# A change to a kernel

A Trainium2 kernel in raw Bass. Each change is traced through the code before it is run; then its result is given, and at the end why.

## The inputs

From the reference program:

~~~python
D_MODEL = 1024
BATCH = 1
SEQ = 1024
DEPTH = 2
N_MEM = 256
EPS = 1e-6
MLA_HEADS = 8
MLA_NOPE = 64
MLA_ROPE = 32
MLA_V = 64
MLA_Q_RANK = 256
MLA_KV_RANK = 128
ROPE_THETA = 10000.0
Q_BLOCK = 128
SSM_HEADS = 4
SSM_HEADDIM = 64
SSM_INNER = SSM_HEADS * SSM_HEADDIM
SSM_GROUPS = 2
SSM_STATE = 64
SSM_CONV = 4
SSM_CHUNK = 128
SSM_XBC = SSM_INNER + 2 * SSM_GROUPS * SSM_STATE
LRU_WIDTH = 256
LRU_BLOCKS = 4
LRU_BLOCK = LRU_WIDTH // LRU_BLOCKS
LRU_CONV = 4
LRU_C = 8.0
MEM_HEADS = 4
MEM_HEAD_DIM = D_MODEL // MEM_HEADS
D_FF = 4 * D_MODEL
MLA_OUT = MLA_HEADS * MLA_V
MIX_WIDTH = MLA_OUT + SSM_INNER + LRU_WIDTH
IN_SPLITS = (
    MLA_Q_RANK,
    MLA_KV_RANK,
    MLA_ROPE,
    SSM_INNER,
    SSM_INNER,
    SSM_GROUPS * SSM_STATE,
    SSM_GROUPS * SSM_STATE,
    SSM_HEADS,
    LRU_WIDTH,
    LRU_WIDTH,
)
D_IN_PROJ = sum(IN_SPLITS)
kernel_name = "hymba_mla_ssd_rglru_trunk"
~~~

The reference program's inputs, by name, type and shape:

~~~text
x: float32 [1, 1024, 1024]
mem: float32 [1, 256, 1024]
positions: int32 [1, 1024]
mix_norm_g: float32 [2, 1024]
w_in: float32 [2, 1024, 1700]
mla_q_norm_g: float32 [2, 256]
mla_kv_norm_g: float32 [2, 128]
mla_w_uq: float32 [2, 256, 768]
mla_w_ukv: float32 [2, 128, 1024]
mla_out_g: float32 [2, 512]
ssm_conv_w: float32 [2, 4, 512]
ssm_conv_b: float32 [2, 512]
ssm_dt_bias: float32 [2, 4]
ssm_a_log: float32 [2, 4]
ssm_d: float32 [2, 4]
ssm_norm_g: float32 [2, 256]
lru_conv_w: float32 [2, 4, 256]
lru_conv_b: float32 [2, 256]
lru_w_a: float32 [2, 4, 64, 64]
lru_b_a: float32 [2, 4, 64]
lru_w_i: float32 [2, 4, 64, 64]
lru_b_i: float32 [2, 4, 64]
lru_lambda: float32 [2, 256]
lru_out_g: float32 [2, 256]
w_out: float32 [2, 1024, 1024]
xattn_norm_g: float32 [2, 1024]
mem_norm_g: float32 [2, 1024]
w_mq: float32 [2, 1024, 1024]
w_mk: float32 [2, 1024, 1024]
w_mv: float32 [2, 1024, 1024]
w_mo: float32 [2, 1024, 1024]
mlp_norm_g: float32 [2, 1024]
w_mlp1: float32 [2, 1024, 4096]
w_mlp2: float32 [2, 4096, 1024]
final_norm_g: float32 [1024]
~~~

## The kernel

This version passes the check below. Parts that the changes do not touch are left out, as marked.

~~~python
from contextlib import ExitStack
import numpy as np
import concourse.bass as bass
from concourse import mybir
F32 = mybir.dt.float32
F32R = mybir.dt.float32r
I32 = mybir.dt.int32
BF16 = mybir.dt.bfloat16
ALU = mybir.AluOpType
ACT = mybir.ActivationFunctionType
AX = mybir.AxisListType
P = 128
DEPTH = 2
T = 1024
HT = 512
NBLK = T // P
# ... lines 17 to 20 left out
HEADS, NOPE, ROPE, DV = 8, 64, 32, 64
DQ = NOPE + ROPE
QR, KVR = 256, 128
SH, SP_, SN, SG = 4, 64, 64, 2
SI = SH * SP_
LW = 256
# ... lines 27 to 30 left out
TILE = 1024
# ... lines 32 to 34 left out
T_CQ, T_CKV, T_MISC, T_XR, T_GT, T_Z, T_XS, T_B, T_C = 0, 2, 3, 4, 6, 8, 10, 12, 13
N_IN = 14
N_TILES = N_IN + 5 * DC + NFB * 8
R_IN = 0
R_OUT = N_IN // 2
# ... lines 40 to 42 left out
U_IN, U_OUT = R_IN, R_OUT
# ... lines 44 to 95 left out
        self.eng, self.sem, self.n = eng, sem, 0
# ... lines 97 to 103 left out
def trunk(nc, xT, memT, posb, ropec, small, final_g, wt, wv, wh, lruw, outT):
    ctx = ExitStack()
    base = 16512
    K = 1024
    def at(name, offset, shape, dt=F32):
        return nc.alloc_sbuf_tensor_at(name, shape, dt, offset=base + offset, align_bytes=4)
    def sem(name):
        return ctx.enter_context(nc.semaphore(name))
    with ctx:
        A, B, RAW = 32 * K, 96 * K, 160 * K
        SPL = RAW + 8 * K
        G1 = SPL + 16 * K
        G2 = G1 + 12 * K
        CST = G2 + 8256
        x = at("x", 0, [P, DC, T])
        hA = at("hA", A, [P, 2, DC, T], F32R)
# ... lines 120 to 122 left out
        kT = [[at(f"kT{c}{h}", A + (16 + 8 * c + 4 * h) * K, [P, T]) for h in range(2)] for c in range(2)]
        y_mla = at("y_mla", A + 32 * K, [P, 4, T])
        v_tok = at("v_tok", A + 48 * K, [P, NBLK, HEADS * DV])
        z_s = at("z_s", B, [P, 2, T])
        xbc = at("xbc", B + 8 * K, [P, 4, T])
        xs_s, b_s, c_s = xbc[:, 0:2, :], xbc[:, 2, :], xbc[:, 3, :]
        xr_s = at("xr_s", B + 24 * K, [P, 2, T])
        gt_s = at("gt_s", B + 32 * K, [P, 2, T])
        cq_s = at("cq_s", B + 40 * K, [P, 2, T])
        ckv_s = at("ckv_s", B + 48 * K, [P, T])
        prob = at("prob", B + 24 * K, [P, 2, T])
        wv_s = at("wv_s", B + 52 * K, [P, HEADS * DV])
# ... lines 135 to 141 stand in the diff
        xv = at("xv", B + 40 * K, [P, 2, D])
        memg = at("memg", B + 48 * K, [P, 2, DC, NMEM], F32R)
        xpT = at("xpT", B + 48 * K, [P, 8, HT])
# ... lines 145 to 152 left out
        ss = at("ss", G1, [P, T])
        rs = at("rs", G1 + 4 * K, [P, T])
        sq = at("sq", G1 + 8 * K, [P, T])
        aU = at("aU", G1, [P, SH, P])
        EL = at("EL", G1 + 2 * K, [P, SH, P])
        EA = at("EA", G1 + 4 * K, [P, SH, P])
        xd = at("xd", G1 + 6 * K, [P, SH, SP_])
        xdd = at("xdd", G1 + 7 * K, [P, SH, SP_])
        sw = at("sw", G1 + 8 * K, [P, SG, 2, P])
# ... lines 162 to 169 stand in the diff
        tri_le = at("tri_le", CST + 512, [P, P])
        tri_gt = at("tri_gt", CST + 1024, [P, P])
        root3 = at("root3", CST + 1536, [P, 3 * NBLK])
        rcol3 = at("rcol3", CST + 1632, [P, 3 * NBLK])
        state = at("state", CST + 2048, [P, 2, SP_])
        sm = at("sm", CST + 2560, [P, NSM])
        o = CST + 2560 + 4 * NSM
        dtt = at("dtt", o, [P, NBLK, SH])
        att = at("att", o + 128, [P, NBLK, SH])
        ones = at("ones", o + 256, [P, 1])
        c8 = at("c8", o + 260, [P, 2, 2])
        root = at("root", o + 276, [P, 8])
        rcol = at("rcol", o + 308, [P, 8])
# ... lines 183 to 186 left out
        aneg = at("aneg", o + 468, [P, SH])
        spt = at("spt", o + 484, [P, 2, 2])
        epsc = at("epsc", o + 500, [P, 1])
# ... lines 190 to 192 left out
        ps = ctx.enter_context(nc.psum_tensor("ps", [P, 8, HT], F32))
        def banks(b, n=2):
            return ps[:, b:b + n, :].rearrange("p b t -> p (b t)")
        rope_d = nc.dram_tensor("rope_tables", [P, T], F32, kind="Internal").ap()
        memn_d = nc.dram_tensor("memory_normed", [P, DC, NMEM], F32, kind="Internal").ap()
        ld_m, ld_p, ld_x, cst, pv, pa, pm, pst, p_sum, p_mm = (
# ... lines 199 to 286 left out
        ld_small, ld_wv, ld_lru, ld_rope, ld_mem = (
# ... lines 288 to 290 left out
        raw_free = [sem(f"raw_free{i}") for i in range(2)]
        w_ready = [sem(f"w_ready{i}") for i in range(2)]
        t_ready = [sem(f"t_ready{i}") for i in range(2)]
        t_free = [sem(f"t_free{i}") for i in range(2)]
        chv, cha = sem("chain_v"), sem("chain_a")
        h_hi, h_lo = sem("h_hi"), sem("h_lo")
        sum_ready, col_ready, root_ready, rcol_ready, bc_ready, bc_done = (
            sem(n) for n in ("sum_ready", "col_ready", "root_ready", "rcol_ready", "bc_ready", "bc_done"))
        sq_ready, sq_used = sem("sq_ready"), sem("sq_used")
        sp_a, sp_v = sem("softplus_a"), sem("softplus_v")
        act_done = sem("act_done")
        conv_done = sem("conv_done")
        gate_ps, gate_done, lru_a, lru_v, lru_xr = (sem(n) for n in ("gate_ps", "gate_done", "lru_a", "lru_v", "lru_xr"))
# ... lines 304 to 310 stand in the diff
        m_aU, m_cz, m_ce, m_sw, m_xd, m_st, m_z = (
            sem(n) for n in ("m_aU", "m_cz", "m_ce", "m_sw", "m_xd", "m_st", "m_z"))
        mix_sum, mix_col, mix_root, mix_rcol, mix_bc, mix_n, mix_hi, mix_lo = (
            sem(n) for n in ("mix_sum", "mix_col", "mix_root", "mix_rcol", "mix_bc", "mix_n", "mix_hi", "mix_lo"))
        mg_v, mg_hi, mg_lo = sem("mg_v"), sem("mg_hi"), sem("mg_lo")
        x_done, xq_done, xk_done, mv_done = (sem(n) for n in ("x_done", "xq_done", "xk_done", "mv_done"))
        xs_ps, xs_max, xs_exp, xp_n, xpt_ps, xpt_sb, xo_ps, xo_hi, xo_lo = (
            sem(n) for n in ("xs_ps", "xs_max", "xs_exp", "xp_n", "xpt_ps", "xpt_sb", "xo_ps", "xo_hi", "xo_lo"))
        hm_t, hm_sq, hm_hi, hm_lo, hm_used = (sem(n) for n in ("hm_t", "hm_sq", "hm_hi", "hm_lo", "hm_used"))
        last_sem = sem("layer_last")
        SCALE = 1.0 / float(np.sqrt(DQ))
        XSCALE = 1.0 / float(np.sqrt(XD))
        N_MIX, N_CQ, N_CKV, N_LRU, N_XA, N_MLP = range(6)
        def g(name, i=0, n=1):
            return sm[:, SM[name] + i:SM[name] + i + n]
# ... lines 326 to 328 left out
        with nc.Fori(0, DEPTH) as layer:
            with nc.Block() as block:
                @block.sync
                def _(sp):
                    sp.dma_start(sm[:, :], small[layer, :, :]).then_inc(ld_small, 16)
                    def load_pair(i, tile):
                        for s in range(2):
                            sp.wait_ge(raw_free[s], i + 1)
                            sp.dma_start(raw[:, s, :], wt[layer, tile + s, :, :]).then_inc(raw_ready[s], 16)
# ... lines 338 to 343 stand in the diff
                        pair_w = wh[layer, 2 * c:2 * c + 2, :, :].rearrange("h p c -> p h c")
                        sp.dma_start(wh_s[c % 2][:, 0:4 * P].rearrange("p (h c) -> p h c", h=2),
                                     pair_w[:, :, 0:2 * P]).then_inc(ld_wh[c % 2], 16)
# ... lines 347 to 357 stand in the diff
                                sp.wait_ge(t_ready[s], R_OUT)
                        elif c == 2:
                            sp.wait_ge(ip_ps, 6)
                        else:
                            sp.wait_ge(side_ps, SIDE_NO["K", 3] + 1)
                        load_heads(c)
                    sp.wait_ge(o_ps, 2 * PAIRS * 2)
                    load_pair(R_OUT, 2 * R_OUT)
                    sp.wait_ge(mix_col, 1)
                    sp.dma_start(mem_s[:, :, :], memn_d).then_inc(ld_mem, 16)
# ... lines 368 to 375 left out
                def _(pool):
# ... lines 377 to 414 left out
                    def gate_z(h):
                        pool.wait_ge(m_st, h + 1)
                        cols = slice(h * P, (h + 1) * P)
                        pool.tensor_tensor(z_s[:, :, cols], z_s[:, :, cols], xs_s[:, :, cols], ALU.mult).then_inc(m_z, 1)
                    def y_square(hf):
                        c, cols = hf // 2, slice((hf % 2) * HT, (hf % 2 + 1) * HT)
                        pool.wait_ge(y_done, hf + 1)
                        if hf < 2:
                            pool.tensor_tensor(acc[:, cols], y_mla[:, c, cols], y_mla[:, c, cols], ALU.mult).then_inc(y_acc, 1)
                            return
                        pool.wait_ge(y_acc, hf)
                        pool.tensor_tensor(ysq[:, :], y_mla[:, c, cols], y_mla[:, c, cols], ALU.mult).then_inc(y_sq, 1)
                        pool.wait_ge(y_sq, hf - 1)
                        pool.tensor_tensor(acc[:, cols], acc[:, cols], ysq[:, :], ALU.add).then_inc(y_acc, 1)
                    for s in range(2):
# ... lines 430 to 439 stand in the diff
                            y_square(2 * c - 1)
                        if c < PAIRS - 1:
                            rope_add(2 * c + 2)
# ... lines 443 to 476 left out
                def _(pe):
                    def tile3(s, buf, rhs, nk=DC, col=0, width=TILE // DC, cols=T, hooks=None, order=None, part_of=None):
                        w_hi = wsp[:, s, 0, :].rearrange("p (k m) -> p k m", m=width)
                        w_lo = wsp[:, s, 1, :].rearrange("p (k m) -> p k m", m=width)
                        n = min(cols, HT)
                        last = None
                        for at_k, k in list(enumerate(order or range(nk)))[part_of or slice(None)]:
                            if hooks:
                                hooks(at_k)
                            for w, part in ((w_hi, 0), (w_hi, 1), (w_lo, 0)):
                                for half in range(cols // n):
                                    last = pe.matmul(ps[:, 2 * buf + half, 0:n], w[:, k, col:col + P],
                                                     rhs(part, k, half * n, n),
                                                     start=(at_k == 0 and w is w_hi and part == 0),
                                                     stop=(at_k == nk - 1 and w is w_lo))
                        return last
                    def pair(r, u, rhs, cols=T, hooks=None, order=None):
                        for s in range(2):
                            pe.wait_ge(w_ready[s], r * 2 + 2)
                            pe.wait_ge(t_free[s], u + 1)
# ... lines 497 to 514 stand in the diff
                            pe.wait_ge(bc_done, N_CKV + 1)
                            pe.wait_ge(ld_lru, 16)
                        for gate in range(2):
                            if ch:
                                pe.wait_ge(gate_done, gate + 1)
                            for half in range(2):
                                last = pe.matmul(ps[:, 4 + 2 * gate + half, :], lw_s[:, gate, ch, :],
                                                 xr_s[:, ch, half * HT:(half + 1) * HT], start=True, stop=True)
                            last.then_inc(gate_ps, 1)
# ... lines 524 to 555 stand in the diff
                            last = pe.matmul(ps[:, bank, :], w[:, k, :], cq_s[:, k, half * HT:(half + 1) * HT],
                                             start=(k == 0), stop=(k == 1))
                        return last
# ... lines 559 to 571 stand in the diff
                            pe.wait_ge(side_a, act_reads(no - 1))
                            pe.wait_ge(side_v, dve_reads(no - 1))
                        aUf = aU[:, :, :].rearrange("p h t -> p (h t)")
                        if kind == "Q":
                            pe.wait_ge(ld_wh[(i // 4) % 2], (i // 8) * 32 + 32)
                            project_q(i // 2, i % 2, 7).then_inc(side_ps, 1)
                        elif kind == "K":
                            project_k(i // 2, i % 2, 7).then_inc(side_ps, 1)
# ... lines 580 to 617 left out
                    def scores(n):
                        c, i, hh = unit(n)
                        q, k = qT[c % 2][hh], kT[c % 2][hh]
                        for j in range(0, i + 1, 4):
                            w = min(4, i + 1 - j) * P
                            dst = ps[:, 2 * (n % 2) + j // 4, 0:w]
# ... lines 624 to 641 left out
                    def outputs(g):
# ... lines 643 to 646 left out
                        for j in range(2 * part + 2):
                            skip = P if j == 2 * part + 1 else 0
                            for hh in range(2):
                                h = 2 * c + hh
                                last = pe.matmul(ps[hh * DV:(hh + 1) * DV, 6, (part % 2) * 2 * P + skip:(part % 2 + 1) * 2 * P],
                                                 v_tok[:, j, h * DV:(h + 1) * DV], probT[hh][:, j, skip:2 * P],
                                                 start=(j == 0), stop=(j == 2 * part + 1))
                        last.then_inc(o_ps, 1)
# ... lines 655 to 663 stand in the diff
                            pe.wait_ge(q_rope, 2 * c + 2)
                    qk_ready(0)
# ... lines 666 to 806 left out
                    with pe.Fori(0, NFB) as b:
# ... lines 808 to 812 left out
                        for j in range(4):
                            s = j % 2
                            pe.wait_ge(w_ready[s], (b * 4 + 2 + j // 2 + R_MLP) * 2 + 2)
                            if j == 0:
# ... lines 817 to 820 left out
                                for m in range(2):
                                    tile3(s, m, of(hm), nk=4, col=m * P, width=2 * P, part_of=slice(3, 4),
                                          hooks=hidden_ready if m == 0 else None).then_inc(t_ready[m], 1)
                                continue
                            for m in range(2):
                                pe.wait_ge(t_free[m], b * 6 + 2 + j + U_MLP + 1)
                                tile3(s, m, of(hm), nk=4, col=m * P, width=2 * P).then_inc(t_ready[m], 1)
                        pe.sem_inc(hm_used, 1)
                @block.scalar
                def _(act):
                    link = Chain(act, cha)
                    def softplus_a(i, v, e, l):
                        act.wait_ge(sp_v, 2 * i + 1)
# ... lines 834 to 861 stand in the diff
                    def lru_act(ch):
                        for gate in range(2):
                            act.wait_ge(gate_ps, 2 * ch + gate + 1)
                            if gate == 0 and ch:
                                act.wait_ge(lru_v, 2 * ch)
                            act.activation(lr[:, gate, :], banks(4 + 2 * gate), ACT.Sigmoid,
                                           bias=g(("b_a", "b_i")[gate], ch)).then_inc(gate_done, 1)
                        act.wait_ge(gate_done, 2 * ch + 2)
# ... lines 870 to 891 stand in the diff
                            ins = act.activation(kT[c % 2][hh][0:NOPE, cols], ps[hh * NOPE:(hh + 1) * NOPE, bank, :], ACT.Copy)
                            if hh or done is ip_a:
                                ins.then_inc(done, 1)
                    def keep_q(head, half, bank, done):
                        cols = slice(half * HT, (half + 1) * HT)
                        act.activation(qT[(head // 2) % 2][head % 2][0:NOPE, cols], ps[0:NOPE, bank, :], ACT.Copy,
                                       scale=SCALE).then_inc(done, 1)
# ... lines 899 to 910 stand in the diff
                        if n >= 2:
                            act.wait_ge(pt_ps, chunks_before(n - 1))
                        act.activation(prob[:, n % 2, 0:w], banks(2 * (n % 2))[:, 0:w], ACT.Exp,
                                       bias=stat(nmx, n), accum_out=stat(esum, n)).then_inc(s_exp, 1)
# ... lines 915 to 934 left out
                    def keep_probs_T(n):
                        i, hh = unit(n)[1:]
# ... lines 937 to 962 left out
                    act.activation(root3[:, 0:2 * NBLK], ps[:, 7, 0:2 * NBLK], ACT.Sqrt, bias=epsc[:, 0:1],
                                   scale=1.0 / (SI // SG))
                    act.activation(root3[:, 2 * NBLK:], ps[:, 7, 2 * NBLK:3 * NBLK], ACT.Sqrt, bias=epsc[:, 0:1],
                                   scale=1.0 / (HEADS * DV)).then_inc(mix_root, 1)
# ... lines 967 to 972 left out
                    def residual_act(i, u, hdst, gain, done):
                        for s in range(2):
                            m = i * 2 + s
                            act.wait_ge(t_free[s], i + u + 2)
                            act.activation(hdst[:, 0, m, :],
                                           x[:, m, :], ACT.Copy,
                                           scale=g(gain, m)).then_inc(h_hi, 1)
# ... lines 980 to 1033 left out
                def _(dve):
                    link = Chain(dve, chv)
                    for s in range(2):
                        dve.sem_inc(t_free[s], 1)
                    dve.sem_inc(hm_used, 1)
                    def softplus_v(i, out, v, e, l):
                        dve.wait_ge(sp_a, i + 1)
                        n = out.shape[-1]
                        u, w = (sq[:, 128:128 + n], sq[:, 192:192 + n])
                        link(dve.tensor_scalar(u, e, 1.0, None, ALU.add))
                        link(dve.tensor_scalar(w, u, -1.0, None, ALU.add))
                        link(dve.tensor_tensor(w, e, w, ALU.subtract))
                        link(dve.reciprocal(u, u))
                        link(dve.tensor_tensor(w, w, u, ALU.mult))
# ... lines 1048 to 1056 stand in the diff
                        dve.scalar_tensor_tensor(hA[:, 1, k, :], x[:, k, :], g("mix_g", k),
                                                 hA[:, 0, k, :].bitcast(F32), ALU.mult, ALU.subtract).then_inc(h_lo, 1)
# ... lines 1059 to 1065 stand in the diff
                    dve.sem_inc(sp_v, 1)
                    softplus_v(0, c8[:, 0, :], spt[:, 0, :], spt[:, 1, :], c8[:, 0, :])
                    link(dve.tensor_scalar(c8[:, 0, :], c8[:, 0, :], 8.0, None, ALU.mult))
                    link(dve.tensor_scalar(c8[:, 1, :], c8[:, 0, :], -1.0, None, ALU.mult))
                    dve.sem_inc(sp_v, 1)
                    dve.tensor_scalar(aneg[:, :], aneg[:, :], -1.0, None, ALU.mult)
# ... lines 1072 to 1081 stand in the diff
                        link(dve.tensor_scalar(out, stage[:, 3:3 + T], w[3], b, ALU.mult, ALU.add))
                        for k in (2, 1, 0):
                            ins = dve.scalar_tensor_tensor(out, stage[:, k:k + T], w[k], out, ALU.mult, ALU.add)
                            if k:
# ... lines 1086 to 1122 stand in the diff
                        link(dve.tensor_tensor(i_, i_, d_, ALU.mult))
                        link(dve.tensor_tensor_scan(d_, a_, i_, 0.0, ALU.mult, ALU.add))
                        dve.wait_ge(act_done, ch + 1)
                        link(dve.tensor_tensor(gt_s[:, ch, :], gt_s[:, ch, :], d_, ALU.mult))
                        dve.sem_inc(lru_v, 1)
                    lru_dve(0)
                    for ch in range(2):
                        take(T_Z + ch, z_s[:, ch, :])
                    lru_dve(1)
                    link(dve.tensor_tensor(sq[:, :], gt_s[:, 0, :], gt_s[:, 0, :], ALU.mult))
# ... lines 1133 to 1176 stand in the diff
                        dve.tensor_reduce(stat(nmx, n), banks(2 * (n % 2))[:, 0:w], AX.X, ALU.max, negate=True).then_inc(s_max, 1)
                    def recip_sums(hf):
                        dve.wait_ge(s_exp, 8 * hf + 8)
                        dve.reciprocal(rinv[:, :, :], esum[:, :, 4 * (hf % 2):4 * (hf % 2) + 4]).then_inc(r_inv, 1)
                    def keep_y(hf):
                        cols = slice((hf % 2) * HT, (hf % 2 + 1) * HT)
                        dve.wait_ge(o_ps, 2 * hf + 2)
                        dve.wait_ge(side_a, act_reads(SIDE_NO["RB", hf]))
                        dve.tensor_tensor(y_mla[:, hf // 2, cols], ps[:, 6, :], rbs[:, :], ALU.mult).then_inc(y_done, 1)
                    def side_dve(kind, h):
# ... lines 1187 to 1207 left out
                        else:
# ... lines 1209 to 1215 left out
                            for gr in range(SG):
                                cols = slice(h * P, (h + 1) * P)
                                ins = dve.scalar_tensor_tensor(xs_s[:, gr, cols], xs_s[:, gr, cols], g("d_skip", gr),
                                                               ps[:, 7, gr * P:(gr + 1) * P], ALU.mult, ALU.add)
                            ins.then_inc(m_st, 1)
                            dve.wait_ge(m_st, h + 1)
# ... lines 1222 to 1228 stand in the diff
                            link.restart()
                        if n + 1 < UNITS:
                            row_max(n + 1)
                        if n and n % NBLK == 0:
# ... lines 1233 to 1476 left out
~~~

## The check

Each version is built for the chip and then run in the instruction-level simulator with its race detector on. The run must end, and the outputs must be finite and agree with the reference within bounds. A version can fail by a data race, a semaphore race, a deadlock, NaN or inf, wrong values, a read of memory that it has not written, or a refusal by the build. The simulator fills memory that was never written with NaN and refuses most reads of bytes that still belong to an earlier tile.

## Change 1, to the kernel above

~~~diff
--- before.py
+++ after.py
@@ -135,7 +135,6 @@
         ysq = at("ysq", B + 52 * K, [P, HT])
         wh0 = at("wh0", B + 54 * K, [P, 2 * WH])
         q_tmp = at("q_tmp", B + 54 * K + 2560, [P, T])
-        rbs = at("rbs", B + 58 * K + 2560, [P, HT])
         lr = at("lr", B + 8 * K, [P, 4, T])
         xq = at("xq", B, [P, DC, T])
         xk = at("xk", B + 32 * K, [P, DC, NMEM])
@@ -162,8 +161,9 @@
         ce = at("ce", G1 + 10 * K, [P, SG, 2, P])
         stage = at("stage", G2, [P, T + 8])
         lw_s = at("lw_s", G2 + 4160, [P, 2, 2, P])
-        cs = at("cs", G2, [P, T])
-        acc = at("acc", G2 + 4 * K, [P, T])
+        cs = [at("cs0", G2 + 6208, [P, HT]), at("cs1", B + 60 * K + 512, [P, HT])]
+        acc = at("acc", G2, [P, T])
+        rbs = at("rbs", G2 + 4160, [P, HT])
         mem_s = at("mem_s", G2, [P, DC, NMEM])
         xprob = at("xprob", G2, [P, 2, XH, NMEM])
         ident = at("ident", CST, [P, P])
@@ -304,7 +304,7 @@
         dt_ps, prep = sem("dt_ps"), sem("prep")
         v_ps, v_done = sem("v_ps"), sem("v_done")
         ip_ps, ip_a, ip_v = sem("first_qk_ps"), sem("first_qk_act"), sem("first_qk_dve")
-        q_rope, k_rope = sem("q_rope"), sem("k_rope")
+        q_rope, k_rope, k_rot = sem("q_rope"), sem("k_rope"), sem("k_rot")
         side_ps, side_a, side_v = sem("side_ps"), sem("side_act"), sem("side_dve")
         s_ps, s_max, s_exp, pt_ps, pt_sb, o_ps = (sem(n) for n in ("s_ps", "s_max", "s_exp", "pt_ps", "pt_sb", "o_ps"))
         r_inv, y_done, y_sq, y_acc = sem("r_inv"), sem("y_done"), sem("y_sq"), sem("y_acc")
@@ -338,6 +338,11 @@
                     load_pair(0, 0)
                     sp.dma_start(lw_s[:, :, :, :], lruw[layer, :, :, :, :]).then_inc(ld_lru, 16)
                     sp.dma_start(wv_s[:, :], wv[layer, :, :]).then_inc(ld_wv, 16)
+                    sp.wait_ge(pst, 32)
+                    for half in range(2):
+                        tokens = slice(half * HT, (half + 1) * HT)
+                        sp.dma_start(cs[half][NOPE:DQ, :], rope_d[0:ROPE, tokens]).then_inc(ld_rope, 16)
+                        sp.dma_start(cs[half][DQ:P, :], rope_d[DQ:P, tokens]).then_inc(ld_rope, 16)
                     with sp.Fori(1, R_OUT) as i:
                         load_pair(i, 2 * i)
                     def load_heads(c):
@@ -347,11 +352,6 @@
                         sp.dma_start(wh_s[c % 2][:, 4 * P:2 * WH].rearrange("p (h c) -> p h c", h=2),
                                      pair_w[:, :, 2 * P:WH]).then_inc(ld_wh[c % 2], 16)
                     load_heads(0)
-                    sp.wait_ge(conv_done, 6)
-                    sp.wait_ge(gate_done, 4)
-                    sp.wait_ge(pst, 32)
-                    sp.dma_start(cs[NOPE:DQ, :], rope_d[0:ROPE, :]).then_inc(ld_rope, 16)
-                    sp.dma_start(cs[DQ:P, :], rope_d[DQ:P, :]).then_inc(ld_rope, 16)
                     for c in range(1, PAIRS):
                         if c == 1:
                             for s in range(2):
@@ -430,10 +430,11 @@
                         pool.wait_ge(t_ready[s], R_OUT)
                     pool.memset(cz[:, :, :], 0.0).then_inc(m_cz, 1)
                     pool.wait_ge(m_cz, 1)
-                    pool.wait_ge(prep, 2)
-                    pool.wait_ge(act_done, 8)
                     rope_add(0)
                     rope_add(1)
+                    pool.wait_ge(prep, 1)
+                    pool.wait_ge(k_rope, 4)
+                    pool.wait_ge(act_done, 8)
                     ssd_inputs(0)
                     for c in range(PAIRS):
                         if c:
@@ -497,18 +498,22 @@
                             tile3(s, s, rhs, cols=cols, hooks=hooks if s == 0 else None, order=order).then_inc(t_ready[s], 1)
                     def of(h):
                         return lambda part, k, c, n: h[:, part, k, c:c + n]
-                    def stats(i, src):
+                    def sum_cols(i, src, cell=0):
                         pe.wait_ge(sum_ready, i + 1)
-                        if i:
-                            pe.wait_ge(bc_done, i)
                         for b in range(NBLK):
-                            last = pe.matmul(ps[:, 7, b:b + 1], src[:, b * P:(b + 1) * P], ones[:, 0:1], start=True, stop=True)
+                            last = pe.matmul(ps[:, 7, cell + b:cell + b + 1], src[:, b * P:(b + 1) * P], ones[:, 0:1],
+                                             start=True, stop=True)
                         last.then_inc(col_ready, 1)
+                    def spread(i, bank=4, cols=rcol):
                         pe.wait_ge(rcol_ready, i + 1)
                         for b in range(NBLK):
-                            last = pe.matmul(ps[:, 4 + b // 4, (b % 4) * P:(b % 4 + 1) * P],
-                                             rcol[:, b:b + 1].to_broadcast([P, P]), ident[:, :], start=True, stop=True)
+                            last = pe.matmul(ps[:, bank + b // 4, (b % 4) * P:(b % 4 + 1) * P],
+                                             cols[:, b:b + 1].to_broadcast([P, P]), ident[:, :], start=True, stop=True)
                         last.then_inc(bc_ready, 1)
+                    def stats(i, src):
+                        pe.wait_ge(bc_done, i)
+                        sum_cols(i, src)
+                        spread(i)
                     def lru_gates(ch):
                         pe.wait_ge(lru_xr, ch + 1)
                         if ch == 0:
@@ -524,32 +529,47 @@
                     def chunk_ready(k):
                         pe.wait_ge(h_hi, k + 1)
                         pe.wait_ge(h_lo, k + 1)
+                    def halves(n, buf, between, free=None):
+                        s, u = n % 2, n // 2
+                        pe.wait_ge(w_ready[s], u * 2 + 2)
+                        if buf < 2:
+                            pe.wait_ge(t_free[s], u + 1)
+                        tile3(s, buf, of(hA), part_of=slice(0, 4))
+                        between()
+                        tile3(s, buf, of(hA), part_of=slice(4, 8)).then_inc(t_ready[s], 1)
+                    def whole(n):
+                        s, u = n % 2, n // 2
+                        pe.wait_ge(w_ready[s], u * 2 + 2)
+                        pe.wait_ge(t_free[s], u + 1)
+                        tile3(s, s, of(hA)).then_inc(t_ready[s], 1)
                     pair(0, U_IN, of(hA), hooks=chunk_ready)
-                    stats(N_MIX, ss)
-                    with pe.Fori(1, 3) as i:
-                        pair(i, i, of(hA))
-                    stats(N_CQ, sq)
-                    stats(N_CKV, lr[:, 1, :])
-                    pair(3, 3, of(hA))
+                    sum_cols(N_MIX, ss)
+                    halves(T_CKV, 2, lambda: spread(N_MIX, bank=6))
+                    whole(T_MISC)
+                    whole(T_XR)
+                    whole(T_XR + 1)
+                    whole(T_GT)
+                    pe.wait_ge(bc_done, N_MIX + 1)
+                    sum_cols(N_CQ, sq)
+                    sum_cols(N_CKV, lr[:, 1, :], cell=NBLK)
+                    def spread_ranks():
+                        spread(N_CQ)
+                        spread(N_CKV, bank=6, cols=rcol3)
+                    pe.wait_ge(t_free[0], T_CKV // 2 + 2)
+                    halves(T_GT + 1, 1, spread_ranks)
                     lru_gates(0)
-                    pair(4, 4, of(hA))
+                    whole(T_Z)
+                    whole(T_Z + 1)
                     lru_gates(1)
-                    pair(5, 5, of(hA))
+                    whole(T_XS)
+                    whole(T_XS + 1)
                     pe.wait_ge(gate_done, 4)
                     for b in range(NBLK):
                         last = pe.transpose(ps[:, 6, b * 32:(b + 1) * 32], ss[0:32, b * P:(b + 1) * P], ident[0:32, 0:32])
                     last.then_inc(dt_ps, 1)
-                    stats(N_LRU, sq)
-                    pair(6, 6, of(hA))
-                    pe.wait_ge(prep, 1)
-                    pe.wait_ge(ld_wv, 16)
-                    pe.wait_ge(t_free[0], U_OUT + 1)
-                    pe.wait_ge(t_free[1], U_OUT + 1)
-                    for b in range(NBLK):
-                        if b == 6:
-                            pe.wait_ge(sp_v, 3)
-                        pe.matmul(ps[:, b, :], ckv_s[:, b * P:(b + 1) * P], wv_s[:, :],
-                                  start=True, stop=True).then_inc(v_ps, 1)
+                    sum_cols(N_LRU, sq)
+                    halves(T_B, 0, lambda: spread(N_LRU))
+                    whole(T_C)
                     def project_q(head, half, bank):
                         w = wh_s[(head // 2) % 2][:, (head % 2) * 2 * P:(head % 2 + 1) * 2 * P].rearrange("p (k c) -> p k c", k=2)
                         for k in range(2):
@@ -559,13 +579,26 @@
                     def project_k(c, half, bank):
                         return pe.matmul(ps[:, bank, :], wh_s[c % 2][:, 4 * P:2 * WH], ckv_s[:, half * HT:(half + 1) * HT],
                                          start=True, stop=True)
+                    pe.wait_ge(prep, 1)
                     pe.wait_ge(ld_wh[0], 32)
                     for n in range(6):
-                        pe.wait_ge(v_done, n + 1)
                         if n < 2:
-                            project_k(0, n, n).then_inc(ip_ps, 1)
-                        else:
-                            project_q((n - 2) // 2, n % 2, n).then_inc(ip_ps, 1)
+                            project_k(0, n, 4 + n).then_inc(ip_ps, 1)
+                            continue
+                        if n == 2:
+                            pe.wait_ge(sp_v, 3)
+                        elif n == 4:
+                            pe.wait_ge(t_free[0], U_OUT + 1)
+                        project_q((n - 2) // 2, n % 2, (4 + n) % 8).then_inc(ip_ps, 1)
+                    pe.wait_ge(ld_wv, 16)
+                    pe.wait_ge(t_free[1], U_OUT + 1)
+                    for b in range(NBLK):
+                        if b >= 2:
+                            pe.wait_ge(ip_a, (2, 4, 5, 6, 7, 8)[b - 2])
+                        if b >= 4:
+                            pe.wait_ge(ip_v, b - 3)
+                        pe.matmul(ps[:, (b + 2) % 8, :], ckv_s[:, b * P:(b + 1) * P], wv_s[:, :],
+                                  start=True, stop=True).then_inc(v_ps, 1)
                     def side(kind, i):
                         no = SIDE_NO[kind, i]
                         if no:
@@ -655,9 +688,10 @@
                     def qk_ready(n):
                         c = unit(n)[0]
                         if n == 0:
-                            pe.wait_ge(ip_a, 8)
-                            pe.wait_ge(ip_v, 4)
+                            pe.wait_ge(v_done, NBLK)
                             pe.wait_ge(k_rope, 4)
+                            pe.wait_ge(q_rope, 1)
+                        elif n == 1:
                             pe.wait_ge(q_rope, 2)
                         elif n % (2 * NBLK) == 0:
                             pe.wait_ge(side_a, act_reads(SIDE_NO["K", 2 * c + 1]))
@@ -834,28 +868,27 @@
                         link(act.activation(e, v, ACT.Abs))
                         link(act.activation(e, e, ACT.Exp, scale=-1.0))
                         act.activation(l, e, ACT.Ln, bias=ones[:, 0:1]).then_inc(sp_a, 1)
-                    def root_of(i, width):
+                    def root_of(i, width, out=root[:, :], cell=0):
                         act.wait_ge(col_ready, i + 1)
-                        act.activation(root[:, :], ps[:, 7, 0:8], ACT.Sqrt, bias=epsc[:, 0:1], scale=1.0 / width)\
+                        act.activation(out, ps[:, 7, cell:cell + NBLK], ACT.Sqrt, bias=epsc[:, 0:1], scale=1.0 / width)\
                             .then_inc(root_ready, 1)
-                    def keep_rstd(i):
+                    def keep_rstd(i, bank=4):
                         act.wait_ge(bc_ready, i + 1)
-                        act.activation(rs[:, :], banks(4), ACT.Copy).then_inc(bc_done, 1)
+                        act.activation(rs[:, :], banks(bank), ACT.Copy).then_inc(bc_done, 1)
                     act.wait_ge(ld_small, 16)
                     act.wait_ge(ld_x, 16)
                     for k in range(DC):
                         act.activation(hA[:, 0, k, :], x[:, k, :], ACT.Copy, scale=g("mix_g", k)).then_inc(h_hi, 1)
                     for k in range(DC):
-                        if k >= 1:
-                            act.wait_ge(sq_used, k)
-                        act.activation(sq[:, :], x[:, k, :], ACT.Square).then_inc(sq_ready, 1)
+                        if k >= 2:
+                            act.wait_ge(sq_used, k - 1)
+                        act.activation((sq, rs)[k % 2][:, :], x[:, k, :], ACT.Square).then_inc(sq_ready, 1)
                     link(act.activation(aneg[:, :], g("a_log", 0, SH), ACT.Exp))
                     softplus_a(0, spt[:, 0, :], spt[:, 1, :], c8[:, 0, :])
                     root_of(N_MIX, D)
-                    keep_rstd(N_MIX)
+                    keep_rstd(N_MIX, bank=6)
                     root_of(N_CQ, QR)
-                    root_of(N_CKV, KVR)
-                    act.wait_ge(pst, 32)
+                    root_of(N_CKV, KVR, out=root3[:, 0:NBLK], cell=NBLK)
                     for ch in range(2):
                         act.wait_ge(t_free[ch], 3 + 2)
                         act.activation(gt_s[:, ch, :], gt_s[:, ch, :], ACT.Gelu_apprx_tanh).then_inc(act_done, 1)
@@ -870,22 +903,21 @@
                         link(act.activation(lr[:, 2, :], lr[:, 0, :], ACT.Exp, scale=c8[:, 1, ch:ch + 1]))
                         act.activation(lr[:, 0, :], lr[:, 0, :], ACT.Tanh, scale=c8[:, 0, ch:ch + 1]).then_inc(lru_a, 1)
                         act.wait_ge(lru_v, 2 * ch + 1)
-                        act.activation(lr[:, 3, :], lr[:, 3, :], ACT.Sqrt, scale=2.0).then_inc(lru_a, 1)
+                        act.activation(lr[:, 3, :], lr[:, 3, :], ACT.Sqrt).then_inc(lru_a, 1)
                     lru_act(0)
                     for ch in range(2):
                         act.wait_ge(t_free[ch], 4 + 2)
                         act.activation(z_s[:, ch, :], z_s[:, ch, :], ACT.Silu).then_inc(act_done, 1)
                     lru_act(1)
-                    for j, dst in enumerate((xs_s[:, 0, :], xs_s[:, 1, :], b_s[:, :], c_s[:, :])):
-                        if j == 0:
-                            root_of(N_LRU, LW)
-                        elif j == 1:
-                            softplus_a(1, sq[:, 0:32], sq[:, 32:64], sq[:, 64:96])
+                    def smooth(j):
+                        dst = (xs_s[:, 0, :], xs_s[:, 1, :], b_s[:, :], c_s[:, :])[j]
                         act.wait_ge(conv_done, 3 + j)
                         act.activation(dst, dst, ACT.Silu).then_inc(act_done, 1)
-                    for b in range(NBLK):
-                        act.wait_ge(v_ps, b + 1)
-                        act.activation(v_tok[:, b, :], ps[:, b, :], ACT.Copy).then_inc(v_done, 1)
+                    root_of(N_LRU, LW)
+                    smooth(0)
+                    softplus_a(1, sq[:, 0:32], sq[:, 32:64], sq[:, 64:96])
+                    smooth(1)
+                    smooth(2)
                     def keep_k(c, half, bank, done):
                         cols = slice(half * HT, (half + 1) * HT)
                         for hh in range(2):
@@ -899,12 +931,17 @@
                     for n in range(6):
                         act.wait_ge(ip_ps, n + 1)
                         if n < 2:
-                            keep_k(0, n, n, ip_a)
+                            keep_k(0, n, 4 + n, ip_a)
                         else:
-                            keep_q((n - 2) // 2, n % 2, n, ip_a)
-                    act.wait_ge(prep, 2)
-                    for c, hh in ((0, 1), (1, 0), (1, 1)):
-                        act.activation(kT[c][hh][NOPE:DQ, :], kT[0][0][NOPE:DQ, :], ACT.Copy).then_inc(k_rope, 1)
+                            keep_q((n - 2) // 2, n % 2, (4 + n) % 8, ip_a)
+                        if n == 1:
+                            act.wait_ge(k_rot, 1)
+                            for hh in range(2):
+                                act.activation(kT[0][hh][NOPE:DQ, :], ss[NOPE:DQ, :], ACT.Copy).then_inc(k_rope, 1)
+                    smooth(3)
+                    for b in range(NBLK):
+                        act.wait_ge(v_ps, b + 1)
+                        act.activation(v_tok[:, b, :], ps[:, (b + 2) % 8, :], ACT.Copy).then_inc(v_done, 1)
                     def probs(n):
                         w = (unit(n)[1] + 1) * P
                         act.wait_ge(s_max, n + 1)
@@ -1048,9 +1085,9 @@
                         link(dve.tensor_tensor(w, w, l, ALU.add))
                         link(dve.scalar_tensor_tensor(out, v, 0.0, w, ALU.max, ALU.add))
                         return out
-                    def rcol_of(i):
+                    def rcol_of(i, out=rcol[:, :], of=root[:, :]):
                         dve.wait_ge(root_ready, i + 1)
-                        dve.reciprocal(rcol[:, :], root[:, :]).then_inc(rcol_ready, 1)
+                        dve.reciprocal(out, of).then_inc(rcol_ready, 1)
                     dve.wait_ge(ld_small, 16)
                     for k in range(DC):
                         dve.wait_ge(h_hi, k + 1)
@@ -1059,7 +1096,7 @@
                     link(dve.memset(ss[:, :], 0.0))
                     for k in range(DC):
                         dve.wait_ge(sq_ready, k + 1)
-                        dve.tensor_tensor(ss[:, :], ss[:, :], sq[:, :], ALU.add).then_inc(sq_used, 1)
+                        dve.tensor_tensor(ss[:, :], ss[:, :], (sq, rs)[k % 2][:, :], ALU.add).then_inc(sq_used, 1)
                         dve.wait_ge(sq_used, k + 1)
                     dve.sem_inc(sum_ready, 1)
                     link(dve.tensor_scalar(spt[:, 0, :], g("lam", 0, 2), -1.0, None, ALU.mult))
@@ -1072,10 +1109,11 @@
                     link(dve.memset(stage[:, 0:3], 0.0))
                     rcol_of(N_MIX)
                     dve.wait_ge(bc_done, N_MIX + 1)
-                    def take(t, out):
+                    def take(t, out, buf=None):
                         s, u = t % 2, t // 2
                         dve.wait_ge(t_ready[s], u + 1)
-                        dve.tensor_tensor(out, banks(2 * s), rs[:, :], ALU.mult).then_inc(t_free[s], 1)
+                        dve.tensor_tensor(out, banks(2 * (s if buf is None else buf)), rs[:, :], ALU.mult)\
+                            .then_inc(t_free[s], 1)
                         dve.wait_ge(t_free[s], u + 2)
                     def conv(t, out, w, b):
                         take(t, stage[:, 3:3 + T])
@@ -1086,37 +1124,44 @@
                                 link(ins)
                         link(ins)
                         dve.sem_inc(conv_done, 1)
-                    dve.wait_ge(pst, 32)
+                    take(T_CQ + 1, cq_s[:, 1, :])
                     take(T_CQ, cq_s[:, 0, :])
-                    take(T_CQ + 1, cq_s[:, 1, :])
                     link(dve.tensor_tensor(sq[:, :], cq_s[:, 0, :], cq_s[:, 0, :], ALU.mult))
                     link(dve.tensor_tensor(lr[:, 0, :], cq_s[:, 1, :], cq_s[:, 1, :], ALU.mult))
                     link(dve.tensor_tensor(sq[:, :], sq[:, :], lr[:, 0, :], ALU.add))
                     dve.sem_inc(sum_ready, 1)
-                    take(T_CKV, ckv_s[:, :])
+                    take(T_CKV, ckv_s[:, :], buf=2)
                     link(dve.tensor_tensor(lr[:, 1, :], ckv_s[:, :], ckv_s[:, :], ALU.mult))
                     dve.sem_inc(sum_ready, 1)
                     take(T_MISC, ss[:, :])
+                    dve.wait_ge(ld_rope, 64)
+                    for half in range(2):
+                        tokens = slice(half * HT, (half + 1) * HT)
+                        dve.tensor_tensor(ss[NOPE:DQ, tokens], ss[NOPE:DQ, tokens], cs[half][NOPE:DQ, :], ALU.mult)
+                        link(dve.tensor_tensor(q_tmp[NOPE:DQ, tokens], ss[DQ:P, tokens], cs[half][DQ:P, :], ALU.mult))
+                    for half in range(2):
+                        dve.tensor_scalar(cs[half][NOPE:P, :], cs[half][NOPE:P, :], SCALE, None, ALU.mult)
+                    link(dve.tensor_tensor(ss[NOPE:DQ, :], ss[NOPE:DQ, :], q_tmp[NOPE:DQ, :], ALU.add))
+                    dve.sem_inc(k_rot, 1)
                     for ch in range(2):
                         conv(T_XR + ch, xr_s[:, ch, :], [g("lru_cw", 4 * ch + k) for k in range(4)], g("lru_cb", ch))
                         dve.sem_inc(lru_xr, 1)
+                    take(T_GT, gt_s[:, 0, :])
                     rcol_of(N_CQ)
+                    rcol_of(N_CKV, out=rcol3[:, 0:NBLK], of=root3[:, 0:NBLK])
                     dve.wait_ge(bc_ready, N_CQ + 1)
                     for k in range(2):
                         last = dve.scalar_tensor_tensor(cq_s[:, k, :], cq_s[:, k, :], g("q_g", k), banks(4), ALU.mult, ALU.mult)
                     last.then_inc(bc_done, 1)
-                    rcol_of(N_CKV)
                     dve.wait_ge(bc_ready, N_CKV + 1)
-                    dve.scalar_tensor_tensor(ckv_s[:, :], ckv_s[:, :], g("kv_g"), banks(4), ALU.mult, ALU.mult)\
+                    dve.scalar_tensor_tensor(ckv_s[:, :], ckv_s[:, :], g("kv_g"), banks(6), ALU.mult, ALU.mult)\
                         .then_inc(bc_done, 1)
-                    for ch in range(2):
-                        take(T_GT + ch, gt_s[:, ch, :])
+                    take(T_GT + 1, gt_s[:, 1, :])
                     def lru_dve(ch):
                         r_, i_, a_, d_ = (lr[:, j, :] for j in range(4))
                         dve.wait_ge(lru_a, 2 * ch + 1)
-                        link(dve.tensor_scalar(d_, r_, 1.0, None, ALU.add))
-                        link(dve.reciprocal(d_, d_))
-                        link(dve.tensor_tensor(d_, d_, r_, ALU.mult))
+                        link(dve.tensor_tensor(d_, a_, a_, ALU.mult))
+                        link(dve.scalar_tensor_tensor(d_, d_, 1.0, r_, ALU.add, ALU.mult))
                         dve.sem_inc(lru_v, 1)
                         link(dve.tensor_tensor(i_, i_, xr_s[:, ch, :], ALU.mult))
                         dve.wait_ge(lru_a, 2 * ch + 2)
@@ -1133,44 +1178,36 @@
                     link(dve.tensor_tensor(lr[:, 3, :], gt_s[:, 1, :], gt_s[:, 1, :], ALU.mult))
                     link(dve.tensor_tensor(sq[:, :], sq[:, :], lr[:, 3, :], ALU.add))
                     dve.sem_inc(sum_ready, 1)
-                    for j, (t, dst) in enumerate(((T_XS, xs_s[:, 0, :]), (T_XS + 1, xs_s[:, 1, :]),
-                                                  (T_B, b_s[:, :]), (T_C, c_s[:, :]))):
-                        if j == 0:
-                            rcol_of(N_LRU)
-                            dve.wait_ge(bc_ready, N_LRU + 1)
-                            for ch in range(2):
-                                last = dve.scalar_tensor_tensor(gt_s[:, ch, :], gt_s[:, ch, :], g("lru_g", ch), banks(4), ALU.mult, ALU.mult)
-                            last.then_inc(bc_done, 1)
-                            dve.sem_inc(prep, 1)
-                        conv(t, dst, [g("ssm_cw", 4 * j + k) for k in range(4)], g("ssm_cb", j))
-                        if j == 0:
-                            dve.wait_ge(dt_ps, 1)
-                            v, e, l = (sq[:, 32 * j:32 * j + 32] for j in range(3))
-                            v3 = v.rearrange("p (b h) -> p b h", h=SH)
-                            link(dve.tensor_tensor(v3, ps[:, 6, 0:256].rearrange("p (b c) -> p b c", c=32)[:, :, 0:SH],
-                                                   g("dt_b", 0, SH).unsqueeze(1).to_broadcast([P, NBLK, SH]), ALU.add))
-                            dve.sem_inc(sp_v, 1)
-                        elif j == 1:
-                            softplus_v(1, dtt[:, :, :].rearrange("p b h -> p (b h)"), v, e, l)
-                            link(dve.tensor_tensor(att[:, :, :], dtt[:, :, :],
-                                                   aneg[:, :].unsqueeze(1).to_broadcast([P, NBLK, SH]), ALU.mult))
-                            link(dve.memset(state[:, :, :], 0.0))
-                    dve.wait_ge(ld_rope, 32)
-                    for s in range(2):
-                        dve.wait_ge(t_ready[s], R_OUT)
-                    dve.tensor_tensor(kT[0][0][NOPE:DQ, :], ss[NOPE:DQ, :], cs[NOPE:DQ, :], ALU.mult)
-                    link(dve.tensor_tensor(q_tmp[NOPE:DQ, :], ss[DQ:P, :], cs[DQ:P, :], ALU.mult))
-                    dve.tensor_scalar(cs[NOPE:P, :], cs[NOPE:P, :], SCALE, None, ALU.mult).then_inc(k_rope, 1)
-                    link(dve.tensor_tensor(kT[0][0][NOPE:DQ, :], kT[0][0][NOPE:DQ, :], q_tmp[NOPE:DQ, :], ALU.add))
+                    def ssm_conv(j):
+                        dst = (xs_s[:, 0, :], xs_s[:, 1, :], b_s[:, :], c_s[:, :])[j]
+                        conv(T_XS + j, dst, [g("ssm_cw", 4 * j + k) for k in range(4)], g("ssm_cb", j))
+                    ssm_conv(0)
+                    dve.wait_ge(dt_ps, 1)
+                    v, e, l = (sq[:, 32 * j:32 * j + 32] for j in range(3))
+                    v3 = v.rearrange("p (b h) -> p b h", h=SH)
+                    rcol_of(N_LRU)
+                    link(dve.tensor_tensor(v3, ps[:, 6, 0:256].rearrange("p (b c) -> p b c", c=32)[:, :, 0:SH],
+                                           g("dt_b", 0, SH).unsqueeze(1).to_broadcast([P, NBLK, SH]), ALU.add))
+                    dve.sem_inc(sp_v, 1)
+                    ssm_conv(1)
+                    softplus_v(1, dtt[:, :, :].rearrange("p b h -> p (b h)"), v, e, l)
+                    link(dve.tensor_tensor(att[:, :, :], dtt[:, :, :],
+                                           aneg[:, :].unsqueeze(1).to_broadcast([P, NBLK, SH]), ALU.mult))
+                    link(dve.memset(state[:, :, :], 0.0))
+                    dve.wait_ge(bc_ready, N_LRU + 1)
+                    for ch in range(2):
+                        last = dve.scalar_tensor_tensor(gt_s[:, ch, :], gt_s[:, ch, :], g("lru_g", ch), banks(4), ALU.mult, ALU.mult)
+                    last.then_inc(bc_done, 1)
                     dve.sem_inc(prep, 1)
-                    dve.wait_ge(k_rope, 1)
+                    ssm_conv(2)
+                    ssm_conv(3)
                     def rotate_q(head, half, bank, done):
                         cols = slice(half * HT, (half + 1) * HT)
                         if head and half == 0:
                             dve.wait_ge(q_rope, head)
                         dve.tensor_tensor(qT[(head // 2) % 2][head % 2][NOPE:DQ, cols], ps[NOPE:DQ, bank, :],
-                                          cs[NOPE:DQ, cols], ALU.mult)
-                        dve.tensor_tensor(q_tmp[NOPE:DQ, cols], ps[DQ:P, bank, :], cs[DQ:P, cols], ALU.mult).then_inc(done, 1)
+                                          cs[half][NOPE:DQ, :], ALU.mult)
+                        dve.tensor_tensor(q_tmp[NOPE:DQ, cols], ps[DQ:P, bank, :], cs[half][DQ:P, :], ALU.mult).then_inc(done, 1)
                     def row_max(n):
                         dve.wait_ge(s_ps, n + 1)
                         w = (unit(n)[1] + 1) * P
@@ -1222,7 +1259,9 @@
                             dve.sem_inc(side_v, 1)
                     for n in range(2, 6):
                         dve.wait_ge(ip_ps, n + 1)
-                        rotate_q((n - 2) // 2, n % 2, n, ip_v)
+                        rotate_q((n - 2) // 2, n % 2, (4 + n) % 8, ip_v)
+                    for hh in range(2):
+                        dve.tensor_copy(kT[1][hh][NOPE:DQ, :], ss[NOPE:DQ, :]).then_inc(k_rope, 1)
                     row_max(0)
                     for n in range(UNITS):
                         if n % (2 * NBLK) == 0:
~~~

### Trace

1. Hunks in order.
- SBUF: `rbs` moves to G2+4160; `cs` becomes two [P,HT] halves at G2+6208 and B+60K+512; `acc` moves to G2.
- New semaphore `k_rot`.
- SP: rope loads become four DMAs before the pair loop (`ld_rope` to 64); the `conv_done`, `gate_done` waits go.
- Pool: `rope_add(0/1)` run before `prep>=1`, `k_rope>=4`, `act_done>=8`.
- PE: `stats` splits into `sum_cols`/`spread`; `halves`/`whole` replace `pair`; CKV uses banks 4-5, spreads use 6-7 or 4-5; first K/Q projections use banks 4,5,6,7,0,1; V uses banks (b+2)%8; `qk_ready` changes.
- ACT: squares alternate `sq`/`rs`; `root_of`, `keep_rstd` take cells and banks; `Sqrt` loses scale 2; `kT[0]` rope rows copied from `ss`.
- DVE: `take` order and `buf`; key rope in `ss`; LRU formula; LRU norm moved; `kT[1]` copies.

2. Do the new addresses overlap? `stage` is G2..G2+4128 (1032 floats), `lw_s` G2+4160..6208, `cs0` G2+6208..8256 = CST. `q_tmp` runs B+54K+2560 to B+60K+512, where `cs1` starts; it ends B+62K+512, below RAW. `acc` aliases `stage`, first written in `y_square` behind `y_done`, after all convolutions. `rbs` aliases `lw_s`; its writer is in left-out lines. No `cs` half overlaps `stage` or `lw_s`, so dropping the `conv_done`/`gate_done` waits on SP is covered within a layer.

3. Early PSUM traffic. `pair(0)` fills banks 0-3. `sum_cols(N_MIX)` writes bank 7 cells 0-7; ACT reads after `col_ready>=1`. `halves(T_CKV, 2, ...)` writes banks 4-5 with `start` only at k=0; `spread(N_MIX, bank=6)` waits `rcol_ready>=1`, which follows ACT's root, then writes 6-7. Its starts touch other banks than the open CKV group. `whole(T_MISC)` (s=1,u=1) waits `t_free[1]>=2`, given by `take(T_CQ+1)`; `whole(T_XR)` (s=0,u=2) waits `t_free[0]>=3`, given by `take(T_CKV)`, which DVE reaches after `take(T_CQ)`. `sum_cols(N_CQ)` follows `bc_done>=1`, ACT's read of banks 6-7. Ordered.

4. Bank 7 between `sum_cols(N_CKV, cell=8)` and `root_of(N_CQ)`. PE waits `sum_ready>=3`, long since given, then writes columns 8-15 straight after incrementing `col_ready` to 2. ACT, on `col_ready>=2`, reads columns 0-7 of the same bank, all 128 partitions. Nothing orders the two; the old `pe.wait_ge(bc_done, i)` did. The Trainium skill, PSUM page, says different columns of one bank and quadrant still collide. This is an unordered bank pair on disjoint bytes.

5. `rs` as square buffer: ACT waits `sq_used>=k-1` for k>=2, the add of k-2. `keep_rstd` writes `rs` after `bc_ready>=1`, downstream of `sum_ready>=1`. Closed.

6. Key rope in place. Writer: `dve.tensor_tensor(ss[NOPE:DQ, tokens], ss[NOPE:DQ, tokens], cs[half][NOPE:DQ, :], ...)` unlinked, followed by `link(...q_tmp...)`. The final add reads `ss[64:96]` after the link on the later instruction; the Trainium skill, PSUM page, states the VectorE queue is strict FIFO, and the link waits on completion of that later op. The `cs` scaling follows the linked reads. `q_tmp[64:96]` output with inputs on partitions 96-127: both SBUF inputs start in quadrant 3. `k_rot` is incremented after the linked add. ACT copies wait `k_rot>=1`. Closed.

7. Does `ss` survive until the copies? `ss` is G1..G1+4K; `aU`, `EL` alias it, written after Pool's `k_rope>=4`. `sq`, `rs` are elsewhere. `cz` memset placement is left out. No printed overwrite.

8. LRU formula. With r=tanh(u), a=exp(-u): old 2r/(1+r) = 1-e^(-2u); new (1+a²)·r = (1+e^(-2u))(1-e^(-2u))/(1+e^(-2u)) = 1-e^(-2u). Equal. `a_` = `lr[:,2]` is linked before the Tanh that increments `lru_a`.

9. Bank 6-7 before `lru_gates(0)`: waits `bc_done>=N_CKV+1`=3; counts are 1 (ACT), 2 (cq), 3 (ckv). Ordered. `spread(N_CQ)` into 4-5 follows `t_free[0]>=3`. `spread(N_CKV, bank=6)` follows `rcol_ready>=3`, after both roots.

10. Bank 6 transposes and bank 7 `sum_cols(N_LRU)` follow `gate_done>=4`. `spread(N_LRU)` writes 4-5, also free then. `sum_cols(N_LRU)` reads `sq` and DVE then writes `v3` into `sq[:,0:32]` after `rcol_of(N_LRU)`, downstream of `col_ready>=4`. Closed.

11. First projections. `prep>=1` is a sequencer `dve.sem_inc(prep, 1)` directly after `last.then_inc(bc_done, 1)`, with no wait between. The two `scalar_tensor_tensor` read `banks(4)`, banks 4-5. PE on `prep>=1` runs `project_k(0, 0, 4)` and `(0, 1, 5)`, overwriting them. The Trainium skill, PSUM page, warns that a sequencer-side increment fires once earlier instructions are dispatched, not completed. In the old code this increment was backed by `t_free[s]>=U_OUT+1` before PE wrote; those came from later DVE engine instructions. In the new code PE's prior waits: `halves(T_B)` `t_free[0]>=7` (take T_XS), `whole(T_C)` `t_free[1]>=7` (take T_XS+1, in `ssm_conv(1)`), both before the norm ops in DVE order. `ld_wh[0]>=32` is a DMA. No `bc_done>=4` wait exists on PE before these projections. So the read of banks 4-5 and the overwrite are ordered only if `sem_inc` counts as completion. Elsewhere DVE puts a link or wait before `sem_inc` (`dve.wait_ge(m_st, h + 1)` then `dve.sem_inc(side_v, 1)`). Same bytes, read against write, unordered.

12. Banks 6,7 at n=2,3: `sp_v>=3` follows the linked `v3` read of bank 6, after `rcol_of(N_LRU)`, hence after ACT's bank 7 read. n=4,5 into banks 0,1 wait `t_free[0]>=8`, take T_B. Closed.

13. V matmuls. `ip_a`: `keep_k` increments twice per call (2, 4), `keep_q` once (5..8). b=0,1 write banks 2,3 after `t_free[1]>=8`. b=2 bank 4 needs 2; b=3 bank 5 needs 4; b=4 bank 6 needs `ip_a>=5`, `ip_v>=1`; b=7 bank 1 needs 8 and 4. Matches. Deadlock check: DVE `rotate_q` head 1 waits `q_rope>=1` from Pool `rope_add(0)`, whose waits are left out; ACT `smooth(3)` needs `conv_done>=6`, before DVE's rotations. No printed cycle.

14. `k_rope`: two increments from ACT, two from DVE; printed waits are all `>=4`, the full count. `rope_add` formerly needed `k_rope>=1` only on DVE. `qk_ready(0)` waits `v_done>=8`, implying `ip_a` 8 and `ip_v` 4. `rotate_q` and `keep_q` share a bank in different quadrants (64-127 against 0-63). `k_rot` reset per layer depends on left-out lines.

15. Weighing. Step 4 gives a PE write and ACT read in bank 7 with no order, met first, on disjoint columns. Step 11 gives PE overwriting banks 4-5 while DVE's reads are fenced only by a bare `sem_inc`. Both are structural and present on every schedule. Values and counts check out. The forecast is a data race report, from bank 7 or from banks 4-5.

Verdict before the run: it fails with a data race (chance of passing: 20 in 100).

### Result

The version failed with a data race.

~~~text
PsumBankConflict: PSUM bank conflict (core 0): Activation READ(ps) and the earlier PE WRITE(ps) both use PSUM bank 7, partitions 0-31, and nothing orders them: the earlier instruction is PE instruction #372 and engine Activation is only synchronized with PE instructions through #364.
Prior Instruction I-1548 :  PE Matmult out=[dt.float32@ps_set+3599:[[4096, 128], [1, 1]]] in=[dt.float32@ones_115_set:[[1, 128], [1, 1]], dt.float32@lr_74_set+1920:[[4096, 128], [1, 128]]] start_tensor_calc=True stop_tensor_calc=True tile_size=(128, 128) tile_position=(0, 0)  update:S[col_ready]++1
Current Instruction I-5170 : ACT Activation wait:S[col_ready]>=2 out=[dt.float32@root_117_set:[[8, 128], [1, 8]]] in=[dt.float32@ps_set+3584:[[4096, 128], [1, 8]], dt.float32@epsc_125_set:[[1, 128], [1, 1]], 0.00390625, 0] func=ActivationFunctionType.Sqrt  update:S[root_ready]++1
~~~

## Trying a fix

Step 4 found this fault. `ps_set+3599` is bank 7 column 15, last write of `sum_cols(N_CKV, lr[:, 1, :], cell=NBLK)`; the Activation, released by `col_ready>=2`, reads from +3584 for `root_of(N_CQ, QR)`. ACT must await both sums. Step 11's bare `sem_inc(prep, 1)` is mended too.

~~~diff
--- before.py
+++ after.py
@@ -888,4 +888,5 @@
                     root_of(N_MIX, D)
                     keep_rstd(N_MIX, bank=6)
+                    act.wait_ge(col_ready, N_CKV + 1)
                     root_of(N_CQ, QR)
                     root_of(N_CKV, KVR, out=root3[:, 0:NBLK], cell=NBLK)
@@ -1199,4 +1200,5 @@
                         last = dve.scalar_tensor_tensor(gt_s[:, ch, :], gt_s[:, ch, :], g("lru_g", ch), banks(4), ALU.mult, ALU.mult)
                     last.then_inc(bc_done, 1)
+                    dve.wait_ge(bc_done, N_LRU + 1)
                     dve.sem_inc(prep, 1)
                     ssm_conv(2)
~~~

With `col_ready>=3` both column sums have completed before ACT reads bank 7, and PE's next write there follows `rcol_ready>=3`. `sum_ready` reaches 3 without waiting on this root, so no cycle arises. `bc_done` reaches 4 with the LRU norm itself, so DVE's new wait ends and `prep` then vouches for the reads of banks 4 and 5. The remaining risk is a later fault in left-out lines, such as Pool's rope additions. Chance of passing: 77 in 100.

The patched version passed the check.

The pass confirms that ordering ACT's root after both column sums cures the bank 7 fault; the patched version was not run on a chip. It gives up the overlap of `root_of(N_CQ, QR)` with the eight CKV matmuls. The wait before `prep` also holds DVE itself until the LRU norm completes. No run tested that hunk alone, so step 11's fault is mended by reading, not proven.

## Why change 1 failed

The rule is the one step 4 cites: two engines must not use one bank and quadrant at once, even on disjoint columns. In the passing kernel the wait on `bc_done` in `stats` kept each set of sums behind the previous norm's root. On a chip an overlap in time raises `PSUM_COLLISION` and can corrupt the read (not run).

The trace in hindsight. The forecast was right. Step 4 decided it: it named the PE write, the ACT read and the lost `bc_done` wait. Step 14 misplaces one wait: the old `dve.wait_ge(k_rope, 1)` stood ahead of DVE's `rotate_q`, while Pool's `rope_add` stood behind `prep>=2` and `act_done>=8`. The result settles that the checker counts disjoint columns of one bank as a conflict, and that bank 7 is reported first, as step 15 ranked it. Step 11's fault on banks 4-5 was never reported; the patched version puts a wait before that increment, so no run shows whether the checker would have flagged it. Steps 2 (writer of `rbs`), 6 (the body of `Chain`), 7 (`cz`, and the writers of `aU` and `EL`), 13 (`rope_add` waits) and 14 (`rope_add`, `k_rot` reset) rested on left-out lines.

To carry over. When a change packs a second matmul result into other columns of a PSUM bank that another engine reads or writes, check that a wait orders the new write against that access, or that the two use different banks or different quadrants. Disjoint columns in one bank and quadrant do not separate the two accesses.
